# A change to a kernel

A Trainium2 kernel in raw Bass. Each change is traced through the code before it is run; then its result is given, and at the end why.

## The inputs

From the reference program:

~~~python
D_MODEL = 2048
BATCH = 1
SEQ = 512
DEPTH = 1
DEC_BATCH = 1
DEC_SEQ = 32
PAST_LEN = 512
CHUNK = 64
Q_BLOCK = 128
SB_HEAD_DIM = 128
SB_WIDTH = D_MODEL // 2
SB_HEADS = SB_WIDTH // SB_HEAD_DIM
RW_HEAD_DIM = 64
RW_WIDTH = D_MODEL // 2
RW_HEADS = RW_WIDTH // RW_HEAD_DIM
RW_DECAY_RANK = 64
RW_A_RANK = 64
RW_GATE_RANK = 128
RW_PROJ = 3 * RW_WIDTH + RW_DECAY_RANK + RW_A_RANK + RW_GATE_RANK
RW_SPLITS = [RW_WIDTH, 2 * RW_WIDTH, 3 * RW_WIDTH, 3 * RW_WIDTH + RW_DECAY_RANK,
             3 * RW_WIDTH + RW_DECAY_RANK + RW_A_RANK]
N_BRANCH = 2
IN_PROJ = 3 * SB_WIDTH + RW_PROJ + N_BRANCH * D_MODEL
IN_SPLITS = [SB_WIDTH, 2 * SB_WIDTH, 3 * SB_WIDTH, 3 * SB_WIDTH + RW_PROJ,
             3 * SB_WIDTH + RW_PROJ + D_MODEL]
PEER_HEADS = 8
PEER_NKEYS = 128
PEER_EXPERTS = PEER_NKEYS * PEER_NKEYS
PEER_QDIM = 256
PEER_HALF = PEER_QDIM // 2
PEER_TOPK = 16
PEER_TOKEN_BLOCK = 128
RMS_EPS = 1e-6
GN_EPS = 64e-5
~~~

The reference program's inputs, by name, type and shape:

~~~text
x_prompt: float32 [1, 512, 2048]
x_sample: float32 [1, 32, 2048]
cache_sb_k: float32 [1, 1, 512, 8, 128]
cache_sb_v: float32 [1, 1, 512, 8, 128]
state_rwkv_wkv: float32 [1, 1, 16, 64, 64]
state_rwkv_shift: float32 [1, 1, 1, 3328]
norm1_g: float32 [1, 2048]
w_in: float32 [1, 2048, 10496]
rw_mu: float32 [1, 3328]
rw_w0: float32 [1, 1024]
rw_w2: float32 [1, 64, 1024]
rw_a0: float32 [1, 1024]
rw_a2: float32 [1, 64, 1024]
rw_g2: float32 [1, 128, 1024]
rw_k_k: float32 [1, 1024]
rw_k_a: float32 [1, 1024]
rw_r_k: float32 [1, 16, 64]
rw_ln_g: float32 [1, 1024]
rw_ln_b: float32 [1, 1024]
w_branch_sb: float32 [1, 1024, 2048]
w_branch_rw: float32 [1, 1024, 2048]
w_out: float32 [1, 2048, 2048]
norm2_g: float32 [1, 2048]
peer_wq: float32 [1, 2048, 2048]
peer_k1: float32 [1, 128, 128]
peer_k2: float32 [1, 128, 128]
peer_u: float32 [1, 16384, 2048]
peer_v: float32 [1, 16384, 2048]
final_norm_g: float32 [2048]
~~~

## The kernel

This version passes the check below. Parts that the changes do not touch are left out, as marked.

~~~python
from contextlib import ExitStack
import numpy as np
import concourse.bass as bass
from concourse import mybir
F32 = mybir.dt.float32
F32R = mybir.dt.float32r
U32 = mybir.dt.uint32
I32 = mybir.dt.int32
ACT = mybir.ActivationFunctionType
ALU = mybir.AluOpType
AX_X = mybir.AxisListType.X
P = 128
D = 2048
KB = D // P
SEQ, DEC, PAST = 512, 32, 512
T = SEQ + DEC
H2 = T // 2
HEADS = 8
RW = 1024
PAIRS = RW // P
CH = 64
CHUNKS = SEQ // CH
# ... lines 23 to 28 left out
PH, NK, TOPK = 8, 128, 16
NEXP = NK * NK
TD = 416
# ... lines 32 to 38 left out
ZCOL = {3: 0, 1: 128, 2: 512, 0: 928}
# ... lines 40 to 43 left out
GBUF = 3
# ... lines 45 to 69 left out
class Sems:
    def __init__(self, nc, ctx):
        self.nc, self.ctx, self.known = nc, ctx, {}
    def __getitem__(self, name):
        if name not in self.known:
            self.known[name] = self.ctx.enter_context(self.nc.semaphore(name))
# ... lines 76 to 88 left out
class Stream:
    def __init__(self, S, raw, hi, lo, base=0):
        self.S, self.raw, self.hi, self.lo, self.base = S, raw, hi, lo, base
        self.loaded = [S["w_loaded0"], S["w_loaded1"]]
        self.hi_done, self.split_done, self.used = S["w_hi"], S["w_split"], S["w_used"]
    def phase(self, base):
        return Stream(self.S, self.raw, self.hi, self.lo, base)
# ... lines 96 to 99 left out
    def load(self, sp, src, c, per=0, i=0):
        sp.wait_ge(self.split_done, 2 * per * i + 2 * (self.base + c) + 2)
# ... lines 102 to 105 left out
    def split_hi(self, act, c, per=0, i=0):
        act.wait_ge(self.loaded[c % 2], per * 8 * i + 16 * ((self.base + c) // 2 + 1))
        act.wait_ge(self.used, 2 * per * i + 2 * (self.base + c) + 2)
        act.activation(self.hi[:, c % 2, :], self.raw[:, c % 2, :], ACT.Copy).then_inc(self.hi_done, 2)
    def split_lo(self, pool, c, per=0, i=0):
        pool.wait_ge(self.hi_done, 2 * per * i + 2 * (self.base + c) + 2)
        pool.tensor_tensor(self.lo[:, c % 2, :], self.raw[:, c % 2, :], self.hi[:, c % 2, :].bitcast(F32),
                           ALU.subtract).then_inc(self.split_done, 2)
    def half(self, t, c, h):
        return t[:, c % 2, :].rearrange("p (k e n) -> p k e n", k=2, e=2)[:, :, h, :]
    def split_hi_half(self, act, c, h):
        if h == 0:
            act.wait_ge(self.loaded[c % 2], 16 * ((self.base + c) // 2 + 1))
        act.wait_ge(self.used, 2 * (self.base + c) + h + 1)
        act.activation(self.half(self.hi, c, h), self.half(self.raw, c, h), ACT.Copy).then_inc(self.hi_done, 1)
    def split_lo_half(self, pool, c, h):
        pool.wait_ge(self.hi_done, 2 * (self.base + c) + h + 1)
        pool.tensor_tensor(self.half(self.lo, c, h), self.half(self.raw, c, h), self.half(self.hi, c, h).bitcast(F32),
                           ALU.subtract).then_inc(self.split_done, 1)
    def ready(self, pe, c, per=0, i=0, half=1):
        pe.wait_ge(self.split_done, 2 * per * i + 2 * (self.base + c) + 5 + half)
    def wait_used(self, eng, c, per=0, i=0, half=1):
        eng.wait_ge(self.used, 2 * per * i + 2 * (self.base + c) + 5 + half)
class Rows:
    def __init__(self, S, A, u_d, ui, uo, before, halves, per, iters, ui_slots, uo_slots):
        self.A, self.u_d, self.ui, self.uo, self.halves, self.per = A, u_d, ui, uo, halves, per
# ... lines 132 to 139 left out
        self.after = (self.first + steps // halves, self.turned0 + self.ni + steps,
                      [self.loaded0[b] + 16 * (steps // self.ni) if b < self.ni else self.loaded0[b] for b in range(4)], self.stored_at)
# ... lines 142 to 145 left out
    def load(self, sp, c, i=0):
# ... lines 147 to 156 left out
    def store(self, sp, c, i=0):
        sp.wait_ge(self.turned, self.per * i + (self.turned0 + c + 1 + self.ni))
        block = row(self.u_d, (self.per // self.halves) * i + (self.first + c // self.halves))
# ... lines 160 to 167 left out
def product(pe, pieces, w_hi, w_lo, x_hi, x_lo, blocks, first=True, last=True):
    blocks = list(range(blocks) if isinstance(blocks, int) else blocks)
    for k in blocks:
        for w, x in ((w_hi, x_hi), (w_hi, x_lo), (w_lo, x_hi)):
            for n, out in enumerate(pieces):
                a = first and k == blocks[0] and w is w_hi and x is x_hi
                z = last and k == blocks[-1] and w is w_lo
                mm = pe.matmul(out, w(k), x(k, n), start=a, stop=z)
        yield mm
def v_rows(A):
    return A["v"].rearrange("(g k p) (h n) -> g h p k n", k=2, p=P, h=2)
def build(nc, A, O):
    ctx = ExitStack()
    with ctx:
        S = Sems(nc, ctx)
        dram = lambda n, s: nc.dram_tensor(n, s, F32, kind="Internal").ap()
        gates_d = dram("gates_d", (2 * KB, P, T))
        o_d = dram("o_d", (KB, P, T))
        h_d = dram("h_d", (KB, P, T))
        g_d = dram("g_d", (GB_N, P, NK, GB_T))
        pre_d = dram("pre_d", (PRE, P, TD))
        u_d = dram("u_d", (NK, P, D))
        accs = ctx.enter_context(nc.psum_tensor("accs", [P, 4, 512], F32))
        acc = [accs[:, 2 * b:2 * b + 2, :] for b in range(2)]
        psS = ctx.enter_context(nc.psum_tensor("psS", [P, 2, 512], F32))
        psR = ctx.enter_context(nc.psum_tensor("psR", [P, 2, 512], F32))
        sball = lambda n, s, d=F32: ctx.enter_context(nc.sbuf_tensor(n, s, d))
# ... lines 195 to 201 stand in the diff
        base["experts"] = at
        with ExitStack() as front:
            sbf = lambda n, s, d=F32: front.enter_context(nc.sbuf_tensor(n, s, d))
            xh = sbf("xh", [P, KB, T], F32R)
            xl = sbf("xl", [P, KB, T], F32R)
            with ExitStack() as ctx1:
                X = ctx1.enter_context(nc.sbuf_tensor("X", [P, KB, T], F32))
                norm(nc, S, "n1", A, par, eps, psS, X, C_N1, src=lambda a, b: A["xT"][:, a:b, :], hi=xh, lo=xl, W=W,
                     ahead=[A["w_in"][0], A["w_in"][8]])
            rows = attention(nc, S, A, O, W.phase(0), [A["w_in"][48], A["w_in"][49]], acc, psS, psR, xh, xl, gates_d, o_d, u_d)
            rows = rwkv(nc, S, A, O, W.phase(base["rwkv"]), [A["w_br"][0], A["w_br"][1]], acc, psS, psR, xh, xl, par, eps, gates_d, o_d, u_d, rows)
        with ExitStack() as back:
            sbk = lambda n, s, d=F32: back.enter_context(nc.sbuf_tensor(n, s, d))
            hh, hl = sbk("hh", [P, KB, T], F32R), sbk("hl", [P, KB, T], F32R)
            load_h = lambda a, b: h_d[a:b].rearrange("k p t -> p k t")
            rows = mix(nc, S, A, W.phase(base["mix"]), [A["w_out"][0], A["w_out"][1]], acc, psS, psR, hh, hl, gates_d, o_d, u_d, rows)
            with ExitStack() as ctx2:
                X = ctx2.enter_context(nc.sbuf_tensor("X2", [P, KB, T], F32))
                out_projection(nc, S, A, W.phase(base["out"]), [A["w_q"][0], A["w_q"][1]], acc, psS, hh, hl, X, u_d, rows)
                norm(nc, S, "n2", A, par, eps, psS, X, C_N2, hi=hh, lo=hl, keep=load_h)
            IDX, GT = sbk("IDX", [P, P], U32), sbk("GT", [P, P])
# ... lines 223 to 229 stand in the diff
def norm(nc, S, tag, A, par, eps, ps, X, gain, src=None, hi=None, lo=None, out=None, W=None, ahead=(), keep=None):
    with ExitStack() as ctx:
        sb = lambda n, s, d=F32: ctx.enter_context(nc.sbuf_tensor(tag + n, s, d))
        SQ, RS, XT, ones = sb("SQ", [P, 2, T]), sb("RS", [P, T]), sb("XT", [P, 4, T]), sb("ones", [P, P])
        sem = lambda n: S[tag + n]
        block = ctx.enter_context(nc.Block())
        @block.sync
        def _(sp):
            if src is not None:
                for q in range(4):
# ... lines 240 to 242 left out
            for c, unit in enumerate(ahead):
                W.load(sp, unit, c)
            if keep is not None:
# ... lines 246 to 248 left out
            if out is not None:
# ... lines 250 to 255 left out
        def _(act):
            for k in range(0 if keep is not None else KB):
                if src is not None and k % 4 == 0:
                    act.wait_ge(sem(f"loaded{k // 4}"), 16)
                if k >= 2:
                    act.wait_ge(sem("summed"), k - 1)
                act.activation(SQ[:, k % 2, :], X[:, k, :], ACT.Square).then_inc(sem("square"), 1)
            if keep is None:
                act.wait_ge(sem("summed"), KB)
            act.wait_ge(sem("set"), 3 if tag == "n1" else 1)
            act.activation(RS[:, :].rearrange("p (h t) -> p h t", h=2), ps[:, :, 0:H2], ACT.Sqrt,
                           bias=eps[:, 0:1], scale=1.0 / D).then_inc(sem("square"), 1)
            for c in range(len(ahead)):
                W.split_hi(act, c)
            if hi is not None:
                for k in range(KB):
                    act.wait_ge(sem("scaled"), k + 2)
                    act.activation(hi[:, k, :], XT[:, k % 4, :], ACT.Copy).then_inc(sem("hi"), 1)
        def split_lo(eng, k):
            eng.wait_ge(sem("hi"), k + 1)
            eng.tensor_tensor(lo[:, k, :], XT[:, k % 4, :], hi[:, k, :].bitcast(F32), ALU.subtract).then_inc(sem(f"lo{k % 2}"), 1)
# ... lines 277 to 287 left out
        def _(pe):
# ... lines 289 to 291 left out
            for k in range(0 if keep is not None else KB):
# ... lines 293 to 296 left out
                mm.then_inc(sem("summed"), 1)
        @block.vector
        def _(dve):
# ... lines 300 to 305 left out
            dve.wait_ge(sem("square"), 1 if keep is not None else KB + 1)
            dve.reciprocal(RS[:, :], RS[:, :]).then_inc(sem("scaled"), 1)
            dve.wait_ge(sem("scaled"), 1)
            for k in range(KB + 2):
                if k < KB:
                    if k >= 4 and hi is not None:
                        dve.wait_ge(sem(f"lo{k % 2}"), (k - 4) // 2 + 1)
# ... lines 313 to 319 left out
def row(t, k):
    return t[k] if isinstance(k, int) else t[bass.ds(k, 1)].rearrange("a p n -> (a p) n")
def unit_product(pe, W, c, acc, xh, xl, per=0, i=0):
# ... lines 323 to 326 left out
def dense_product(pe, W, c, out, xh, xl, per=0, i=0):
# ... lines 328 to 331 left out
def attention(nc, S, A, O, W, ahead, acc, psS, psR, xh, xl, gates_d, o_d, u_d):
    with ExitStack() as ctx:
# ... lines 334 to 340 left out
        UI, UO = sb("at_UI", [P, 2, D]), sb("at_UO", [P, 2, D])
        TURNS = AT_ROWS // HEADS
        R = Rows(S, A, u_d, lambda b: UI[:, b, :], lambda b: UO[:, b, :], None, 1, TURNS, HEADS, 2, 2)
# ... lines 344 to 346 left out
        def z_at(kb, q0=None):
            b = bank_of[kb]
            lo = ZCOL[kb] - zcols[b].start
# ... lines 350 to 389 left out
        def _(pe):
# ... lines 391 to 393 left out
            with pe.Fori(0, HEADS) as i:
# ... lines 395 to 421 left out
                pe.transpose(psR[0:DEC, 1, 0:P], VT[:, SEQ:T], cst["ident"][:, :]).then_inc(S["vt_ready"], 1)
# ... lines 423 to 445 left out
        def _(act):
# ... lines 447 to 451 left out
            with act.Fori(0, HEADS) as i:
                act.wait_ge(S["at_o_read"], i + 1)
                act.wait_ge(S["kv_stored"], 32 * i + 16)
                for u, (dst, scale) in enumerate(((QT, SM_SCALE), (KT, 1.0), (VT, 1.0))):
                    W.wait_used(act, u, UNITS, i)
                    act.activation(dst[:, 0:T].rearrange("p (h t) -> p h t", h=2), acc[u % 2][:, :, 0:H2], ACT.Copy,
                                   scale=scale).then_inc(S["at_acc_free"], 1)
# ... lines 459 to 469 left out
                act.activation(NA[:, :], NA[:, :], ACT.Exp, scale=-1.0).then_inc(S["act_sp"], 1)
# ... lines 471 to 480 left out
                act.activation(VTM[0:DEC, 4, :], psR[0:DEC, 1, 0:P], ACT.Copy).then_inc(S["vtm_evac"], 1)
# ... lines 482 to 490 left out
            act.wait_ge(S["kv_stored"], 32 * HEADS + 16)
            act.wait_ge(S["gate_stored"], 16 * HEADS + 16)
            act.wait_ge(S["o_stored"], 16 * HEADS + 16)
        @block.vector
        def _(dve):
# ... lines 496 to 498 left out
            with dve.Fori(0, HEADS) as i:
# ... lines 500 to 503 left out
                for n, b in enumerate("ABC"):
                    ch(dve.scalar_tensor_tensor(SPL[:, zcols[b]], zbank[b], 0.0, NA[:, zcols[b]], ALU.max, ALU.add), wait=False)
# ... lines 506 to 523 left out
def rwkv(nc, S, A, O, W, ahead, acc, psS, psR, xh, xl, par, eps, gates_d, o_d, u_d, before):
    with ExitStack() as ctx:
# ... lines 526 to 546 left out
        LTR, MTR = sb("LTR", [P, 9, 2, CH]), sb("MTR", [P, 9, 2, CH])
# ... lines 548 to 550 left out
        UO = sb("rw_UO", [P, 2, D // 2])
# ... lines 552 to 555 left out
        TURNS = 2 * RW_ROWS // PAIRS
        R = Rows(S, A, u_d, lambda b: (LTR.rearrange("p a b n -> p (a b n)"), MTR.rearrange("p a b n -> p (a b n)"),
# ... lines 558 to 619 left out
        def _(pe):
# ... lines 621 to 634 left out
            with pe.Fori(0, PAIRS) as i:
                def gates():
# ... lines 637 to 703 left out
                for n, slots in ((4, range(0, 4)), (5, range(4, 8)), (6, (8,))):
                    slot(n)
                    pass_waits()
                    at = 256 if n == 6 else 0
# ... lines 708 to 801 left out
                last = chain + CHUNKS
# ... lines 803 to 818 left out
        def _(act):
# ... lines 820 to 824 left out
            def evacuate(c, per, i, ready):
# ... lines 826 to 828 left out
                act.activation(EX[:, S0 + 1:S0 + 1 + DEC], acc[c % 2][:, 1, SEQ - H2:H2], ACT.Copy).then_inc(S["rw_acc_free"], 1)
# ... lines 830 to 839 left out
            def gate(i, u):
# ... lines 841 to 843 left out
                act.activation(both(GB[:, :]), acc[c % 2][:, :, 0:H2], ACT.Sigmoid).then_inc(S["rw_acc_free"], 1)
                act.wait_ge(S["rw_acc_free"], UNITS * i + c + 3)
                act.dma_start(gates_d[bass.ds(3 * i + GATE0 + u, 1)].rearrange("a p n -> (a p) n"), GB[:, :]).then_inc(S["rw_gate_stored"], 16)
            with act.Fori(0, PAIRS) as i:
# ... lines 848 to 859 left out
                act.activation(PP[:, :], CC[:, :], ACT.Exp, scale=-KAPPA).then_inc(S["rw_decay"], 1)
                act.activation(SG[:, :], SG[:, :], ACT.Exp, scale=-KAPPA).then_inc(S["rw_decay"], 1)
                act.wait_ge(S["rw_decay"], 4 * i + 1)
                act.activation(CC[:, :], CC[:, :], ACT.Exp, scale=KAPPA).then_inc(S["rw_decay"], 1)
# ... lines 864 to 866 left out
                act.activation(T1[:, :], KM[:, 0:E], ACT.Square, scale=col("k_k")).then_inc(S["rw_square"], 1)
# ... lines 868 to 871 left out
                for t in range(5):
                    act.wait_ge(S["rw_tm"], 5 * i + t + 1)
                    if t == 0:
                        for b in (2, 3):
                            act.wait_ge(R.stored[b], 64 * (TURNS // 4) * i + (R.stored0[b] + 64 * (TURNS // 4) + 64))
# ... lines 877 to 887 left out
                act.activation(both(SG[:, :]), psS[:, :, 0:EH], ACT.Sqrt, bias=eps[:, 1:2],
                               scale=1.0 / CH).then_inc(S["rw_s_free"], 1)
# ... lines 890 to 892 left out
                act.dma_start(o_d[bass.ds(HEADS + i, 1), :, 0:SEQ].rearrange("a p n -> (a p) n"), RM[:, 0:SEQ]).then_inc(S["rw_stored"], 16)
                act.dma_start(o_d[bass.ds(HEADS + i, 1), :, SEQ:T].rearrange("a p n -> (a p) n"), RM[:, S0:S0 + DEC]).then_inc(S["rw_stored"], 16)
# ... lines 895 to 898 left out
            act.wait_ge(S["rw_gate_stored"], 48 * PAIRS + 16)
            act.wait_ge(S["rw_stored"], 64 * PAIRS + 32)
        @block.vector
        def _(dve):
# ... lines 903 to 913 left out
            def mix(ch, dst, mu, at, ready):
# ... lines 915 to 922 left out
            with dve.Fori(0, PAIRS) as i:
# ... lines 924 to 990 left out
                rs(dve.tensor_tensor(tt18, tt18, over(eye, 18), ALU.add), wait=False)
# ... lines 992 to 1016 left out
                for q in range(2):
                    ps = ready(p + 5 + q)
                    o = chunks(AR[:, 1, 0:SEQ], q)
                    rs(dve.tensor_tensor(o, o, slots(ps[:, 0:256], 4), ALU.add), wait=False)
                    read(dve.tensor_copy(chunks(AR[:, 0, 0:SEQ], q), slots(ps[:, 256:512], 4)))
                for q in range(2):
                    ps = ready(p + 7 + q)
                    rs(dve.tensor_tensor(DI[:, q:8:2, :], slots(ps[:, 0:256], 4), over(eye, 4), ALU.add), wait=False)
# ... lines 1025 to 1030 left out
                rs(dve.tensor_tensor(AR[:, 1, smp], AR[:, 1, smp], ps[:, 0:DEC], ALU.add), wait=False)
                rs(dve.tensor_copy(AR[:, 0, smp], ps[:, 64:64 + DEC]), wait=False)
                rs(dve.tensor_tensor(DI[:, 8, :], ps[:, 128:192], eye, ALU.add), wait=False)
# ... lines 1034 to 1036 left out
                for c in range(CHUNKS):
                    ps = ready(chain + c)
                    if c == 0:
                        rs(dve.scalar_tensor_tensor(SF[:, :], ps[:, CH:2 * CH], send, K0[:, 8, :], ALU.mult, ALU.add), wait=False)
                        rs(dve.tensor_tensor(YY[:, S0:S0 + DEC], ps[:, 2 * CH:2 * CH + DEC], AR[:, 0, S0:S0 + DEC], ALU.add), wait=False)
# ... lines 1042 to 1050 left out
                dve.scalar_tensor_tensor(both(T1[:, :]), psS[:, :, 0:EH], -1.0 / CH, both(YY[:, :]), ALU.mult,
                                         ALU.add).then_inc(S["rw_s_free"], 1)
# ... lines 1053 to 1060 left out
def mix(nc, S, A, W, ahead, acc, psS, psR, mh, ml, gates_d, o_d, u_d, before):
    with ExitStack() as ctx:
# ... lines 1063 to 1065 left out
        N = 2
        flat_of = OF.rearrange("p a t -> p (a t)")
        part = lambda n: lambda b: flat_of[:, n * (D // 2):(n + 1) * (D // 2)]
        R = Rows(S, A, u_d, part(0), part(1), before, 2, N, KB // N, 1, 1)
# ... lines 1070 to 1073 left out
        def _(sp):
# ... lines 1075 to 1078 left out
            def block_pair(i, last):
                for u in range(N):
                    sp.wait_ge(S["mx_sum"], N * i + u + 1)
                    for g in range(2):
                        sp.dma_start(G[:, u, g, :], row(gates_d, N * i + u + KB * g)).then_inc(S[f"mx_gates{u}"], 16)
# ... lines 1084 to 1124 left out
        def _(dve):
# ... lines 1126 to 1131 left out
            with dve.Fori(0, KB // N) as i:
                for u in range(N):
# ... lines 1134 to 1140 left out
                    dve.tensor_tensor(MX[:, u, :], g[:, 0, :], g[:, 1, :], ALU.add).then_inc(S["mx_sum"], 1)
# ... lines 1142 to 1147 left out
def out_projection(nc, S, A, W, ahead, acc, psS, mh, ml, X, u_d, before):
    with ExitStack() as ctx:
        sb = lambda n, s, d=F32: ctx.enter_context(nc.sbuf_tensor(n, s, d))
        SQ, ones = sb("wo_SQ", [P, 2, T]), sb("wo_ones", [P, P])
        UI, UO = sb("wo_UI", [P, 3, D]), sb("wo_UO", [P, 3, D])
        N = 2
        R = Rows(S, A, u_d, lambda b: UI[:, b, :], lambda b: UO[:, b, :], before, 1, 3, KB // N, 3, 3)
# ... lines 1155 to 1208 left out
        def _(dve):
# ... lines 1210 to 1214 left out
            with dve.Fori(0, KB // N) as i:
                for u in range(N):
# ... lines 1217 to 1220 left out
                    dve.tensor_tensor(h, acc[u][:, :, 0:H2], h, ALU.add).then_inc(S["wo_sum"], 1)
def retrieval(nc, S, A, W, ahead, acc, psS, psR, hh, hl, IT, IDX, GT, pre_d):
    with ExitStack() as ctx:
# ... lines 1224 to 1227 left out
        V, I = sb("V", [P, 5, 2, TOPK]), sb("I", [P, 5, 2, TOPK], U32)
# ... lines 1229 to 1235 left out
        N = 2
# ... lines 1237 to 1244 left out
        def _(sp):
# ... lines 1246 to 1253 left out
            def blocks(i, last):
                for u in range(2):
                    W.load(sp, ahead[u] if last else row(A["u"], N * i + u + 2), U0 + u + 2, N, i)
                for u in range(2):
                    sp.wait_ge(S["tk_q"], N * i + U0 + u + 3)
                    sp.dma_start(row(pre_d, N * i + u), GEL[:, u, :]).then_inc(S[f"tk_kept{u}"], 16)
# ... lines 1260 to 1262 left out
            for u in range(2):
                sp.wait_ge(S[f"tk_kept{u}"], 16 * (TAIL // 2) + 16)
# ... lines 1265 to 1304 left out
        def _(act):
# ... lines 1306 to 1310 left out
            with act.Fori(0, PH) as i:
                for u in range(N):
                    W.wait_used(act, u, N, i)
                    act.activation(halves(QT[:, u, :]), acc[u][:, :, 0:H2], ACT.Copy).then_inc(S["tk_q"], 1)
# ... lines 1315 to 1320 left out
            def blocks(i):
                for u in range(2):
                    W.wait_used(act, U0 + u, N, i)
                    act.wait_ge(S[f"tk_kept{u}"], 16 * i + 16)
                    act.activation(GEL[:, u, :], acc[u][:, 0, 0:TD], ACT.Gelu).then_inc(S["tk_q"], 1)
# ... lines 1326 to 1338 left out
        def _(dve):
# ... lines 1340 to 1347 left out
            with dve.Fori(0, PH) as i:
# ... lines 1349 to 1368 left out
                for t in range(5):
                    n = rows(t)
                    add = dve.tensor_tensor(ca[0:n, t], V[0:n, t, 0, :].unsqueeze(2).to_broadcast([n, TOPK, TOPK]),
# ... lines 1372 to 1374 left out
                best16(lambda t: CA[0:rows(t), t, :], lambda t: CA2[0:rows(t), t, :], best,
                       lambda t, n: POS[0:rows(t), t, eight(n)], list(range(5)))
# ... lines 1377 to 1381 left out
                row = iota[:, 0:TOPK].unsqueeze(1).to_broadcast([P, TOPK, TOPK])
                for u, o in ((0, CA), (1, CA2)):
                    for t in range(5):
                        o3 = o[:, t, :].rearrange("p (k a) -> p k a", a=TOPK)
                        eq = dve.tensor_tensor(o3, PHF[:, t, u, :].unsqueeze(2).to_broadcast([P, TOPK, TOPK]), row, ALU.is_equal)
# ... lines 1387 to 1394 left out
                for u, o in ((0, CA), (1, CA2)):
                    got = dve.tensor_reduce(OUT[:, u, :, bass.ds(i, 1), :].rearrange("p t a k -> p t (a k)"),
                                            o.rearrange("p t (k a) -> p t k a", a=TOPK), AX_X, ALU.add)
# ... lines 1398 to 1401 left out
            flat = [P, 5 * PH, TOPK]
# ... lines 1403 to 1407 left out
            dve.tensor_reduce(total, g, AX_X, ALU.add).then_inc(S["tk_gate"], 1)
            dve.wait_ge(S["tk_gate"], 2)
            dve.reciprocal(total, total).then_inc(S["tk_gate"], 1)
            dve.wait_ge(S["tk_gate"], 3)
            dve.tensor_tensor(g, g, total.unsqueeze(2).to_broadcast(flat), ALU.mult).then_inc(S["tk_gate"], 1)
            picked = lambda a: OUT[:, a, 3].rearrange("p h k -> p (h k)")
            dve.scalar_tensor_tensor(IDX[:, :], picked(0), float(NK), picked(1), ALU.mult, ALU.add)
            dve.wait_ge(S["tk_gate"], 4)
            dve.tensor_copy(GT[:, :], picked(2)).then_inc(S["tk_gather"], 1)
# ... lines 1417 to 1424 stand in the diff
        iota = sb("gm_iota", [P, P])
        ONE = sb("ONE", [P, 3, 4, 2, P])
        STG = sb("STG", [P, 2, NK, GB_T])
        GEL = sb("GEL", [P, 2, TD])
        QUADS, N = GB_T // 4, 4
        STEPS = [2, 2, 3, 2, 3, 2, 3, 2, 3, 2, 3, 2, 3]
        ITER = GB_N // 2
        MIDDLE = QUADS // 2
        bank = lambda q: (psS, psR)[q % 4 // 2][:, q % 2, :]
# ... lines 1434 to 1437 left out
        def _(sp):
            sp.dma_start(iota[:, :], A["cst"][:, CST_AT["iota"][0]:CST_AT["iota"][0] + P]).then_inc(S["gm_cst"], 16)
            def token_block(i, par, last):
                for u in range(2):
                    c = 2 * par + u
                    W.load(sp, ahead[u] if last else row(A["u"], N * i + c + 2 + TAIL), c + 2, N, i)
                for u in range(2):
                    c = 2 * par + u
                    sp.wait_ge(S["gm_gelu"], N * i + c + 3)
                    sp.dma_start(row(pre_d, N * i + c + TAIL), GEL[:, u, :]).then_inc(S[f"gm_kept{u}"], 16)
                sp.wait_ge(S["gm_evac"], QUADS * (2 * i + par + 1) + 4)
                sp.dma_start(g_d[bass.ds(2 * i + par, 1)].rearrange("a p n t -> (a p) (n t)"),
# ... lines 1450 to 1455 left out
            for n in range(2):
                sp.wait_ge(S[f"gm_stored{n}"], 16 * ITER + 16)
                sp.wait_ge(S[f"gm_kept{n}"], 16 * GB_N + 16)
# ... lines 1459 to 1464 left out
        def _(dve):
            dve.wait_ge(S["gm_cst"], 16)
            with dve.Fori(0, GB_N) as i:
# ... lines 1468 to 1475 left out
        def _(pe):
            pe.sem_inc(S["gm_summed"], 3)
            with pe.Fori(0, ITER) as i:
# ... lines 1479 to 1486 left out
                for par in range(2):
                    for q in range(QUADS):
# ... lines 1489 to 1493 left out
                        for _ in range(STEPS[q]):
                            next(background)
                next(background, None)
        @block.scalar
        def _(act):
# ... lines 1499 to 1503 left out
            def token_block(i, par):
                def unit_done(u):
                    c = 2 * par + u
                    W.wait_used(act, c, N, i)
                    act.wait_ge(S[f"gm_kept{u}"], 16 * (2 * i + par) + 16)
                    act.activation(GEL[:, u, :], acc[c % 2][:, 0, 0:TD], ACT.Gelu).then_inc(S["gm_gelu"], 1)
                    W.split_hi(act, c + 2, N, i)
                act.wait_ge(S[f"gm_stored{par}"], 16 * i + 16)
                for q in range(QUADS):
# ... lines 1513 to 1515 left out
                    if q == MIDDLE:
                        unit_done(0)
                unit_done(1)
# ... lines 1519 to 1521 left out
def experts(nc, S, A, W, accs, psS, psR, H, load_h, hh, hl, IDX, GT, g_d, pre_d, u_d):
    with ExitStack() as ctx:
        sb = lambda n, s, d=F32: ctx.enter_context(nc.sbuf_tensor(n, s, d))
        G = sb("Ge", [P, 2, GB_N, 2, GB_T])
        GE = sb("GE", [P, 2, TD])
        chi, clo = sb("chi", [P, 2, 2, TD], F32R), sb("clo", [P, 2, 2, TD], F32R)
        R, Y = sb("R", [P, GBUF, D]), sb("Y", [P, D])
        HD, identr = sb("HD", [P, P]), sb("identr", [P, P], F32R)
        GROUPS = NK // 2
        N = 8
        v_units = v_rows(A)
# ... lines 1533 to 1550 stand in the diff
        def _(sp):
            def u_unit(c, i, k):
                W.load(sp, row(A["u"], k), c, N, i)
            def v_unit(c, i, group, half, per=N):
                src = v_units[group, half] if isinstance(group, int) else v_units[bass.ds(group, 1), half].rearrange("g p k n -> (g p) k n")
                W.load(sp, src, c, per, i)
            def gates(group, slot, count):
                sp.wait_ge(S["ex_coef"], count)
                src = g_d.rearrange("b p n t -> p b n t")
                if isinstance(group, int):
                    a = src[:, :, 2 * group:2 * group + 2, :]
                else:
                    a = src[:, :, bass.ds(2 * group, 2), :]
                sp.dma_start(G[:, slot].rearrange("p b n t -> p b (n t)"), a.rearrange("p b n t -> p b (n t)")).then_inc(S[f"ex_gates{slot}"], 16)
            def kept(group):
                for k in range(2):
                    sp.wait_ge(S["ex_gelu"], 2 * group + k + 1)
                    sp.dma_start(GE[:, k, :], row(pre_d, 2 * group + k)).then_inc(S[f"ex_kept{k}"], 16)
            a, w = CST_AT["ident"]
# ... lines 1570 to 1585 stand in the diff
                        W.load(sp, A["u"][PRE + h], C0 + h)
            with sp.Fori(0, FIRST // 2 - 1) as i:
                first_groups(i)
            first_groups(FIRST // 2 - 1, True)
            def groups(i, part=2):
                g = FIRST + 2 * i
                u_unit(C0 + 2, i, 2 * g + 2)
                u_unit(C0 + 3, i, 2 * g + 3)
                gates(g + 1, 1, 2 * g + 2)
                v_unit(C0 + 4, i, g, 0)
                v_unit(C0 + 5, i, g, 1)
                if part == 2:
                    u_unit(C0 + 6, i, 2 * g + 4)
                    u_unit(C0 + 7, i, 2 * g + 5)
                    gates(g + 2, 0, 2 * g + 4)
                c = C0 + (8 if part == 2 else 6)
                v_unit(c, i, g + 1, 0)
                v_unit(c + 1, i, g + 1, 1)
# ... lines 1604 to 1607 left out
        def _(pool):
            issued = [0]
            def gather(count):
                for _ in range(count):
                    n = issued[0]
                    if n == len(gathers):
                        return
                    kind, s = gathers[n]
                    pool.wait_ge(S["gx_done"], n + 1)
                    pool.indirect_dma_start(R[:, n % GBUF, :], None, u_d.rearrange("m e d -> (m e) d") if kind == "u" else A["v"],
                                            bass.IndirectOffsetOnAxis(IDX[:, s:s + 1], 0)).then_inc(S[f"gx_loaded{n % GBUF}"], 16)
                    issued[0] += 1
            def lo(c, h):
                if c < UNITS:
                    W.split_lo_half(pool, c, h)
# ... lines 1623 to 1661 stand in the diff
                    mm.then_inc(W.used, 1)
            def v_products(c, i, par, half, group, per=N):
# ... lines 1664 to 1681 stand in the diff
            for k in range(KB):
                for q in range(4):
                    out, one = accs[:, q, 32 * k:32 * k + 32], identr[:, 32 * q:32 * q + 32]
                    pe.matmul(out, hh[:, k, TD:T], one, start=k == 0, stop=False, skip_group_check=True)
                    mm = pe.matmul(out, hl[:, k, TD:T], one, start=False, stop=True, skip_group_check=True)
            mm.then_inc(S["ex_x"], 1)
            u_products(C0 + 1, 0, PRE + 1)
            def groups(i, part=2):
                g = FIRST + 2 * i
                u_products(C0 + 2, i, 2 * g + 2)
                u_products(C0 + 3, i, 2 * g + 3)
                v_products(C0 + 4, i, 0, 0, g)
                v_products(C0 + 5, i, 0, 1, g)
                if part == 2:
                    u_products(C0 + 6, i, 2 * g + 4)
                    u_products(C0 + 7, i, 2 * g + 5)
                else:
                    pe.wait_ge(S["gx_done"], GBUF + len(gathers))
                    for k in range(KB):
                        mm = pe.transpose(accs[:, k // 4, k % 4 * P:(k % 4 + 1) * P], Y[:, k * P:(k + 1) * P], identr[:, :].bitcast(F32))
                    mm.then_inc(S["ex_yt"], 1)
                c = C0 + (8 if part == 2 else 6)
                v_products(c, i, 1, 0, g + 1)
                v_products(c + 1, i, 1, 1, g + 1)
# ... lines 1706 to 1709 left out
        def _(act):
            act.sem_inc(S["ex_gelu"], 2)
            act.wait_ge(S["ex_cst"], 16)
            act.activation(identr[:, :], Y[:, 0:P], ACT.Copy).then_inc(S["ex_ident"], 1)
            def kept(count):
                g, k = count // 2, count % 2
                act.wait_ge(S[f"ex_kept{k}"], 16 * g + 16)
                act.wait_ge(S["ex_coef"], count + 1)
                act.activation(u_bank(count), GE[:, k, :], ACT.Copy).then_inc(S["ex_gelu"], 1)
            def coef_hi(count):
                act.wait_ge(S["ex_prod"], count + 1)
                act.activation(chi[:, count // 2 % 2, count % 2, :], u_bank(count), ACT.Copy).then_inc(S["ex_chi"], 1)
# ... lines 1722 to 1736 stand in the diff
                        a = act.activation(HD[:, m:m + 1], HD[:, m:m + 1], ACT.Copy, scale=GT[:, m:m + 1])
                    a.then_inc(S["gx_coef"], 1)
            for count in range(2):
                kept(count)
# ... lines 1741 to 1772 stand in the diff
            dve.sem_inc(S["ex_added"], 4)
            dve.sem_inc(S["gx_done"], GBUF)
            dve.wait_ge(S["ex_ident"], 1)
            def scale(count):
                par, k = count // 2 % 2, count % 2
                if k == 0:
                    dve.wait_ge(S[f"ex_gates{par}"], 16 * (count // 4) + 16)
                dve.wait_ge(S["ex_gelu"], count + 3)
                x = u_bank(count).rearrange("p (b t) -> p b t", b=GB_N)
                dve.tensor_tensor(x, x, G[:, par, :, k, :], ALU.mult).then_inc(S["ex_prod"], 1)
            def coef_lo(count):
# ... lines 1784 to 1791 stand in the diff
                        dve.wait_ge(S["ex_v"], 12 * group + 6 * half + d - d // 4 + 1)
# ... lines 1793 to 1813 stand in the diff
                        dve.wait_ge(S["gx_done"], GBUF + gathers.index(("v", x - 1)) + 1)
                        dve.scalar_tensor_tensor(Y[:, :], r, HD[:, x:x + 1], Y[:, :], ALU.mult, ALU.add).then_inc(S["gx_done"], 1)
            def coefficients(g):
                for count in (2 * g, 2 * g + 1):
                    scale(count)
                for count in (2 * g, 2 * g + 1):
                    coef_lo(count)
            coefficients(0)
            for g in range(FIRST):
# ... lines 1823 to 1849 stand in the diff
                dve.tensor_tensor(h, accs[:, b, :].rearrange("p (k t) -> p k t", k=4), h, ALU.add)
            add(0, UNITS - 2, GROUPS - 1)
            add(1, UNITS - 1, GROUPS - 1)
def layout(x):
    c = np.ascontiguousarray
    f = lambda a: np.asarray(a)
    def blocks(w):
        k, n = w.shape
        return c(w.reshape(k // P, P, n // P, P).transpose(2, 1, 0, 3).reshape(n // P, P, k))
    def cols(v):
        return v.reshape(-1, P).T
    A = {}
# ... lines 1862 to 1865 left out
    A["cv"] = c(f(x["cache_sb_v"])[0, 0].reshape(4, P, HEADS, P).transpose(2, 1, 0, 3))
    w2a2 = np.concatenate([f(x["rw_w2"])[0], f(x["rw_a2"])[0]], axis=0)
    A["lora"] = c(np.stack([w2a2, f(x["rw_g2"])[0]], axis=1).reshape(P, 2, PAIRS, P).transpose(2, 0, 1, 3))
    A["s0T"] = c(f(x["state_rwkv_wkv"])[0, 0].transpose(0, 2, 1).reshape(PAIRS, P, CH))
    mu = f(x["rw_mu"])[0]
    per = {"mu_r": mu[0:RW], "mu_k": mu[RW:2 * RW], "mu_v": mu[2 * RW:3 * RW], "w0": x["rw_w0"][0],
           "a0": x["rw_a0"][0], "k_k": x["rw_k_k"][0], "k_a": x["rw_k_a"][0],
           "r_k": f(x["rw_r_k"])[0].reshape(-1), "ln_g": x["rw_ln_g"][0], "ln_b": x["rw_ln_b"][0]}
    pairs = np.stack([cols(f(per[n])) for n in PAR], axis=2).reshape(P, PAIRS * NPAR)
# ... lines 1875 to 1885 left out
OUTS = {"kT": (HEADS, P, T), "vT": (HEADS, P, T), "wkvp": (PAIRS, P, CH), "wkvs": (PAIRS, P, CH), "shift": (P, 26, 2), "yT": (P, KB, T)}
def kernel(**inputs):
# ... lines 1888 to 1891 left out
    A = {n: nc.dram_tensor("in_" + n, a.shape, F32, kind="ExternalInput").ap() for n, a in arrays.items()}
    O = {n: nc.dram_tensor("out_" + n, s, F32, kind="ExternalOutput").ap() for n, s in OUTS.items()}
# ... lines 1894 to 1902 left out
~~~

## The check

Each version is built for the chip and then run in the instruction-level simulator with its race detector on. The run must end, and the outputs must be finite and agree with the reference within bounds. A version can fail by a data race, a semaphore race, a deadlock, NaN or inf, wrong values, a read of memory that it has not written, or a refusal by the build. The simulator fills memory that was never written with NaN and refuses most reads of bytes that still belong to an earlier tile.

## Change 1, to the kernel above

~~~diff
--- before.py
+++ after.py
@@ -195,7 +195,7 @@
         par = sball("par", [P, NCOL])
         eps = sball("eps", [P, 2])
         W = Stream(S, sball("raw", [P, 2, D]), sball("whi", [P, 2, D], F32R), sball("wlo", [P, 2, D], F32R))
-        counts = {"attention": 4 * HEADS, "rwkv": 6 * PAIRS + 2, "mix": KB, "out": KB, "retrieval": 2 * PH + TAIL, "gates": PRE - TAIL}
+        counts = {"attention": 4 * HEADS, "rwkv": 6 * PAIRS + 2, "mix": KB, "out": KB, "retrieval": 2 * PH + TAIL, "gates": 2 * GB_N}
         base, at = {}, 0
         for name, count in counts.items():
             base[name], at = at, at + count
@@ -223,7 +223,7 @@
             with ExitStack() as picks:
                 IT = picks.enter_context(nc.sbuf_tensor("IT", [P, 3, TD], F32))
                 retrieval(nc, S, A, W.phase(base["retrieval"]), [A["u"][TAIL], A["u"][TAIL + 1]], acc, psS, psR, hh, hl, IT, IDX, GT, pre_d)
-                gate_matrix(nc, S, A, W.phase(base["gates"]), [v_rows(A)[0, 0], v_rows(A)[0, 1]], acc, psS, psR, hh, hl, IT, g_d, pre_d)
+                gate_matrix(nc, S, A, W.phase(base["gates"]), [A["u"][PRE - 2], A["u"][PRE - 1]], acc, psS, psR, hh, hl, IT, g_d, pre_d)
             H = sbk("H", [P, KB, T])
             experts(nc, S, A, W.phase(base["experts"]), accs, psS, psR, H, load_h, hh, hl, IDX, GT, g_d, pre_d, u_d)
             norm(nc, S, "nf", A, par, eps, psS, H, C_NF, out=O["yT"])
@@ -1417,8 +1417,9 @@
             dve.wait_ge(S["tk_gather"], 1)
 GB_T = 52
 GB_N = TD // GB_T
-TAIL = 8
-PRE = TAIL + 2 * GB_N
+TAIL = 10
+START = 2
+PRE = TAIL + 2 * GB_N + START
 def gate_matrix(nc, S, A, W, ahead, acc, psS, psR, hh, hl, IT, g_d, pre_d):
     with ExitStack() as ctx:
         sb = lambda n, s, d=F32: ctx.enter_context(nc.sbuf_tensor(n, s, d))
@@ -1533,18 +1534,22 @@
         block = ctx.enter_context(nc.Block())
         FIRST = PRE // 2
         ITER = (GROUPS - FIRST) // 2 - 1
-        C0 = 2 * FIRST
+        C0 = START + 2 * FIRST
         UNITS = C0 + 2 + N * ITER + 6
         u_bank = lambda c: psS[:, c % 2, 0:TD]
-        v_bank = lambda d, per: psR[:, d % 2, 0:TD] if per == N else accs[:, d % 4, 0:TD]
+        v_banks = [psR[:, 0, 0:TD], psR[:, 1, 0:TD], psS[:, 0, 0:TD]]
+        v_bank = lambda d, per: v_banks[d % 3] if per == N else accs[:, d % 4, 0:TD]
+        early = R[:, 2, 0:2 * TD].rearrange("p (k t) -> p k t", k=2)
         gathers, phases = [], []
         dotted = summed = 0
         for j in range(GROUPS - FIRST):
-            known = dotted
-            nv = min(known - summed, 2 + j % 2 if dotted < P else 5)
-            nu = min(5 - nv, P - dotted)
-            phases.append((dotted, nu, summed, nv, len(gathers)))
-            gathers += [("v", summed + n) for n in range(nv)] + [("u", dotted + n) for n in range(nu)]
+            in_u, in_v = 4, 2 if j else 0
+            nv = min(dotted - summed, 3 if dotted < P else in_u + in_v)
+            nu = min(in_u + in_v - nv, P - dotted)
+            us, vs = [("u", dotted + n) for n in range(nu)], [("v", summed + n) for n in range(nv)]
+            order = us[:1] + vs + us[1:]
+            phases.append((order[:in_u], order[in_u:], len(gathers)))
+            gathers += order
             dotted, summed = dotted + nu, summed + nv
         assert dotted == P and summed == P, (dotted, summed)
         @block.sync
@@ -1570,16 +1575,23 @@
             kept(0)
             gates(0, 0, 1)
             sp.dma_start(Y[:, 0:P], A["cst"][:, a:a + w]).then_inc(S["ex_cst"], 16)
+            for h in range(2):
+                v_unit(2 + h, 0, 0, h)
+            for k in range(START):
+                sp.wait_ge(S["ex_early"], k + 1)
+                sp.dma_start(row(pre_d, PRE - START + k), early[:, k, :]).then_inc(S["ex_early_kept"], 16)
             def first_groups(i, last=False):
+                if last:
+                    sp.wait_ge(S["ex_early_kept"], 16 * START)
                 kept(2 * i + 1)
                 gates(2 * i + 1, 1, 4 * i + 2)
                 for h in range(2):
-                    v_unit(2 + h, i, 2 * i + 1, h, 4)
+                    v_unit(START + 2 + h, i, 2 * i + 1, h, 4)
                 if not last:
                     kept(2 * i + 2)
                     gates(2 * i + 2, 0, 4 * i + 4)
                     for h in range(2):
-                        v_unit(4 + h, i, 2 * i + 2, h, 4)
+                        v_unit(START + 4 + h, i, 2 * i + 2, h, 4)
                 else:
                     gates(FIRST, 0, 2 * FIRST)
                     for h in range(2):
@@ -1623,39 +1635,33 @@
             for c in range(2, C0 + 2):
                 for h in range(2):
                     lo(c, h)
-                if c == 2:
+                if c == 6:
+                    pool.wait_ge(S["ex_early_kept"], 16 * START)
                     gather(GBUF)
-            gather(1)
-            lo(C0 + 2, 0)
-            gather(1)
-            lo(C0 + 2, 1)
-            gather(1)
-            lo(C0 + 3, 0)
-            gather(1)
-            lo(C0 + 3, 1)
-            gather(1)
-            for g in range(FIRST, GROUPS - 1):
-                c = C0 + 2 + 4 * (g - FIRST) + 2
-                gather(1)
-                lo(c, 0)
-                gather(1)
-                lo(c, 1)
-                gather(1)
-                lo(c + 1, 0)
-                gather(1)
-                lo(c + 1, 1)
-                gather(1)
-                for n in range(2):
-                    for h in range(2):
-                        lo(c + 2 + n, h)
+            for j, (in_u, in_v, _) in enumerate(phases):
+                c = C0 + 2 if j == 0 else C0 + 4 * j
+                for h in range(4):
+                    lo(c + h // 2, h % 2)
+                    gather(1 if h < len(in_u) else 0)
+                if j == 0:
+                    continue
+                lo(c + 2, 0)
+                gather(1 if in_v else 0)
+                lo(c + 2, 1)
+                lo(c + 3, 0)
+                gather(len(in_v) - 1 if in_v else 0)
+                lo(c + 3, 1)
             assert issued[0] == len(gathers)
         @block.tensor
         def _(pe):
-            def u_products(c, i, count):
-                pe.wait_ge(S["ex_coef"], count + 1)
+            def u_products(c, i, count=None):
+                if count is not None:
+                    pe.wait_ge(S["ex_coef"], count + 1)
+                    if c % 2 == 0:
+                        pe.wait_ge(S["ex_added"], 8 * count - 13)
                 for h in range(2):
                     W.ready(pe, c, N, i, h)
-                    for mm in product(pe, [u_bank(c)], lambda k: W.hi[:, c % 2, k * P:(k + 1) * P], lambda k: W.lo[:, c % 2, k * P:(k + 1) * P],
+                    for mm in product(pe, [psR[:, c % 2, 0:TD] if count is None else u_bank(c)], lambda k: W.hi[:, c % 2, k * P:(k + 1) * P], lambda k: W.lo[:, c % 2, k * P:(k + 1) * P],
                                       lambda k, n: hh[:, k, 0:TD], lambda k, n: hl[:, k, 0:TD],
                                       [*range(4 * h, 4 * h + 4), *range(4 * h + 8, 4 * h + 12)], first=h == 0, last=h == 1):
                         pass
@@ -1664,18 +1670,23 @@
                 if half == 0:
                     pe.wait_ge(S["ex_coef"], 2 * group + 4)
                 for d in range(8):
-                    n = 16 * group + 8 * half + d
+                    at = 8 * half + d
+                    n = 16 * group + at
                     if d % 4 == 0:
                         W.ready(pe, c, per, i, d // 4)
-                    pe.wait_ge(S["ex_added"], n + (3 if per == N else 1))
+                    if per == N and at == 2 and not (isinstance(group, int) and group == GROUPS - 1):
+                        pe.wait_ge(S["ex_coef"], 2 * group + 5)
+                    pe.wait_ge(S["ex_added"], n + 1 if per != N else n + 2 if at >= 3 else n - at + 4)
                     w = lambda t: lambda k: t[:, c % 2, k * 1024 + d * P:k * 1024 + (d + 1) * P]
                     x = lambda t: lambda k, n: t[:, par, k, :]
-                    for mm in product(pe, [v_bank(d, per)], w(W.hi), w(W.lo), x(chi), x(clo), 2):
+                    for mm in product(pe, [v_bank(at, per)], w(W.hi), w(W.lo), x(chi), x(clo), 2):
                         pass
                     mm.then_inc(W.used if d % 4 == 3 else S["ex_v"], 1)
+            for k in range(START):
+                u_products(k, 0)
             with pe.Fori(0, FIRST // 2) as i:
                 for c in range(4):
-                    v_products(c, i, c // 2, c % 2, 2 * i + c // 2, 4)
+                    v_products(START + c, i, c // 2, c % 2, 2 * i + c // 2, 4)
             u_products(C0, 0, PRE)
             pe.wait_ge(S["ex_added"], 16 * FIRST + 4)
             pe.wait_ge(S["ex_ident"], 1)
@@ -1722,15 +1733,19 @@
             def unit_done(c, gelu=False):
                 if c + 2 < UNITS:
                     W.split_hi_half(act, c + 2, 0)
+                if c < START:
+                    W.wait_used(act, c)
+                    act.activation(early[:, c, :], psR[:, c, 0:TD], ACT.Gelu).then_inc(S["ex_early"], 1)
                 if gelu:
                     W.wait_used(act, c)
                     act.activation(u_bank(c), u_bank(c), ACT.Gelu).then_inc(S["ex_gelu"], 1)
                 if c + 2 < UNITS:
                     W.split_hi_half(act, c + 2, 1)
             def gather_gelu(j):
-                s, n, _, nv, at = phases[j]
-                if n:
-                    act.wait_ge(S["gx_done"], GBUF + at + nv + n)
+                dots = [x for kind, x in phases[j][0] + phases[j][1] if kind == "u"]
+                if dots:
+                    s, n = dots[0], len(dots)
+                    act.wait_ge(S["gx_done"], GBUF + gathers.index(("u", dots[-1])) + 1)
                     act.activation(HD[:, s:s + n], HD[:, s:s + n], ACT.Gelu).then_inc(S["gx_gelu"], 1)
                     act.wait_ge(S["gx_gelu"], j + 1)
                     for m in range(s, s + n):
@@ -1741,32 +1756,32 @@
             act.wait_ge(S["ex_gates0"], 16)
             for q in range(4):
                 act.dma_start(H[:, 4 * q:4 * q + 4, :], load_h(4 * q, 4 * q + 4)).then_inc(S[f"ex_h{q}"], 16)
+            unit_done(0)
             for count in range(2):
                 coef_hi(count)
+            unit_done(1)
             for g in range(FIRST):
                 if g + 1 < FIRST:
                     for count in (2 * g + 2, 2 * g + 3):
                         kept(count)
                     for count in (2 * g + 2, 2 * g + 3):
                         coef_hi(count)
-                unit_done(2 * g)
-                unit_done(2 * g + 1)
+                unit_done(START + 2 * g)
+                unit_done(START + 2 * g + 1)
             unit_done(C0, True)
             coef_hi(PRE)
             unit_done(C0 + 1, True)
+            gather_gelu(0)
+            coef_hi(PRE + 1)
             for g in range(FIRST, GROUPS - 1):
                 c = C0 + 2 + 4 * (g - FIRST)
-                coef_hi(2 * g + 1)
                 unit_done(c, True)
-                if g == FIRST:
-                    gather_gelu(0)
                 coef_hi(2 * g + 2)
                 unit_done(c + 1, True)
+                coef_hi(2 * g + 3)
                 unit_done(c + 2)
+                unit_done(c + 3)
                 gather_gelu(g + 1 - FIRST)
-                if g == GROUPS - 2:
-                    coef_hi(2 * g + 3)
-                unit_done(c + 3)
         @block.vector
         def _(dve):
             dve.sem_inc(S["ex_coef"], 2)
@@ -1784,8 +1799,8 @@
                 par, k = count // 2 % 2, count % 2
                 dve.wait_ge(S["ex_chi"], count + 1)
                 dve.tensor_tensor(clo[:, par, k, :], u_bank(count), chi[:, par, k, :].bitcast(F32), ALU.subtract).then_inc(S["ex_coef"], 1)
-            def add(half, c, group, per=N):
-                for d in range(8):
+            def add(half, c, group, per=N, at=0, to=8):
+                for d in range(at, to):
                     if per != N and d % 4 == 0:
                         dve.wait_ge(S[f"ex_h{2 * half + d // 4}"], 16)
                     if d % 4 < 3:
@@ -1793,21 +1808,18 @@
                     else:
                         W.wait_used(dve, c, half=d // 4)
                     h = H[:, 8 * half + d, 0:TD]
-                    dve.tensor_tensor(h, v_bank(d, per), h, ALU.add).then_inc(S["ex_added"], 1)
+                    dve.tensor_tensor(h, v_bank(8 * half + d, per), h, ALU.add).then_inc(S["ex_added"], 1)
             def rows_of(j, a, b):
-                s, nu, t, nv, at = phases[j]
-                for m in range(a, min(b, nu + nv)):
+                in_u, in_v, at = phases[j]
+                for m, (kind, x) in list(enumerate(in_u + in_v))[a:b]:
                     n = at + m
                     r = R[:, n % GBUF, :]
                     dve.wait_ge(S[f"gx_loaded{n % GBUF}"], 16 * (n // GBUF) + 16)
-                    if m >= nv:
-                        x = s + m - nv
+                    if kind == "u":
                         dve.tensor_tensor_reduce(r, r, accs.rearrange("p b n -> p (b n)"), 1.0, 0.0, ALU.mult, ALU.add,
                                                  HD[:, x:x + 1]).then_inc(S["gx_done"], 1)
                     else:
-                        x = t + m
-                        if m == 0:
-                            dve.wait_ge(S["gx_coef"], 1 + max(p for p in range(j) if phases[p][1] and phases[p][0] <= t + nv - 1))
+                        dve.wait_ge(S["gx_coef"], 1 + next(p for p in range(j) if ("u", x) in phases[p][0] + phases[p][1]))
                         if x == 0:
                             dve.tensor_scalar(Y[:, :], r, HD[:, 0:1], None, ALU.mult).then_inc(S["gx_done"], 1)
                             continue
@@ -1823,27 +1835,29 @@
                 if g + 1 < FIRST:
                     coefficients(g + 1)
                 for h in range(2):
-                    add(h, 2 * g + h, g, 4)
+                    add(h, START + 2 * g + h, g, 4)
             scale(PRE)
             dve.wait_ge(S["ex_x"], 1)
             rows_of(0, 0, 1)
             coef_lo(PRE)
-            rows_of(0, 1, 5)
+            rows_of(0, 1, 4)
+            scale(PRE + 1)
+            coef_lo(PRE + 1)
             for g in range(FIRST, GROUPS - 1):
                 j, c = g + 1 - FIRST, C0 + 2 + 4 * (g - FIRST)
-                scale(2 * g + 1)
-                rows_of(j, 0, 1)
-                coef_lo(2 * g + 1)
-                rows_of(j, 1, 3)
+                rows_of(j, 0, 3)
                 scale(2 * g + 2)
                 rows_of(j, 3, 4)
                 coef_lo(2 * g + 2)
+                scale(2 * g + 3)
+                add(0, c + 2, g, to=2)
+                coef_lo(2 * g + 3)
+                add(0, c + 2, g, at=2, to=5)
                 rows_of(j, 4, 5)
-                add(0, c + 2, g)
-                if g == GROUPS - 2:
-                    scale(2 * g + 3)
-                    coef_lo(2 * g + 3)
-                add(1, c + 3, g)
+                add(0, c + 2, g, at=5)
+                add(1, c + 3, g, to=2)
+                rows_of(j, 5, 6)
+                add(1, c + 3, g, at=2)
             dve.wait_ge(S["ex_yt"], 1)
             for b in range(4):
                 h = H[:, 4 * b:4 * b + 4, TD:T]
~~~

### Trace

1. Hunks in order.
- `counts["gates"]` becomes `2 * GB_N` = 16; the units ahead of `gate_matrix` become `A["u"][PRE-2]` and `A["u"][PRE-1]`.
- `TAIL` 10, `START` 2, `PRE` 28: sizes of `pre_d` and of the retrieval phase.
- `C0 = START + 2*FIRST`; `v_banks` are psR0, psR1, psS0; `early` lies in `R[:, 2]`; `phases` is a new schedule.
- sync: `v_unit(2+h)`, stores of `early`, shifted unit numbers.
- gpsimd: first gathers move to c == 6; gathers follow `phases`.
- tensor: early `u_products`, new `ex_added` and `ex_coef` waits.
- scalar: `early` Gelu, `gather_gelu`, new `coef_hi` places.
- vector: partial `add`, `rows_of` by kind, new order.

2. Counts. FIRST = 14, ITER = 50//2 - 1 = 24, C0 = 30, UNITS = 30+2+192+6 = 230. Needed: 2 early u units, 128 v units, 100 later u units, which is 230. Retrieval covers u 0..9, `gate_matrix` covers 10..25 (last row 4*3+3+10 = 25), early covers 26 and 27. `pre_d` has 28 rows, each written once. All phase counts are even (32, 50, 16, 16, 26, 16), so slot parity holds. The block loops of retrieval are left out; the printed `16 * (TAIL // 2) + 16` follows TAIL.

3. Unit numbers on sync. Group 0 is units 2,3. Trip i loads group 2i+1 at units 4i+4+h and group 2i+2 at 4i+6+h, equal to START+2g+h. The last trip, i=6, gives group 13 at 28,29, then u 28,29 at C0 = 30,31. The tensor engine uses `START + c` with per 4, the same numbers; `unit_done(START + 2*g)` and `add(h, START + 2*g + h, ...)` agree.

4. Can the early part deadlock or race? Units 0,1 were split as ahead units. PE runs u 0 into psR0. ACT `unit_done(0)` needs unit 2 loaded, and sync loads 2 and 3 before waiting on `ex_early`. ACT then writes `early`, then `coef_hi(0)`, `coef_hi(1)`; PE's group 0 waits `ex_coef` 4, which needs both. No cycle. psR is not written again until group 14, since per 4 uses accs; that comes after ACT's later `coef_hi` results, so the Gelu read is ordered.

5. `early` against the gathers. The two stores total 32 on `ex_early_kept`. Pool waits 32 before gather 2 writes `R[:, 2]`; sync waits 32 before `kept(13)` reads rows 26,27. Only the full total is used, as the Trainium skill's DMA page requires; partial counts say nothing about landed bytes. The lines hold. 832 of 2048 columns are used, so there is no overrun.

6. Phases by hand. j=0: nv 0, nu 4; (dotted, summed) = (4,0). j=1: nv 3, nu 3; (7,3), order u,v,v,v | u,u. j=20 starts at 61 dotted, 57 summed and ends 64, 60. j=42 starts at 127, 123: nv 3, nu 1, ending 128, 126. j=43: nv 2, ending 128, 128. Later phases are empty. The assertion holds and there are 256 gathers. Every phase 0..42 has dots, so `gx_gelu` j+1 and `gx_coef` 1+p count correctly. Each v row's p is below j because nv is bounded by `dotted - summed` at the phase start.

7. Gathers. Gather n waits `gx_done` n+1; with the initial 3, that means row n-3 is finished, so its slot is free. Pool issues 3 first, then one per row of a phase, and returns at 256. In phase j>0, gather position m needs row m. Rows 3, 4 and 5 are loaded by positions 0, 1 and 2, placed after `lo(c,0)`, `lo(c,1)` and `lo(c+1,0)`. Those need the hi splits in ACT's unit_done for this group's two u units. DVE row 3 precedes `coef_lo(2g+2)`, but its split half comes before the Gelu in `unit_done(c)`, so it does not wait on that coefficient. Position 5 needs row 5 and sits before `lo(c+3,1)`; DVE reaches row 5 after adds 8 and 9, which need only `lo(c+1,0)` on the current v unit. Closed.

8. Is psS0 safe as a v bank? at = 2,5,8,11,14 use it. Before at=2, `ex_coef >= 2*group+5`: initial 2 plus coefficients 0..2g+2 is 2g+5, so ACT and DVE are done with u result 2g+2. For at >= 3, `ex_added >= n+2` is initial 4 plus n-2 adds, meaning n-3 is added, the last user of that bank. For at < 3, n-at+4 means all earlier groups are added. Next u result 2g+4 waits 8(2g+4)-13 = 16g+19, exactly at=14 of group g (16g+15+4). With g=14: 243 and 243. At count 28 the wait is 211, reached during the first groups; at 30 it is 227, within their 228. Group 63 has no next u result; its half-0 wait of `ex_coef` 130 covers all 128 coefficients. The PSUM page's bank × quadrant rule is met: ACT and DVE work on psS1 while PE may write psS0.

9. Accumulation flags. A start clears bits over a whole bank, and now u and v groups share psS0. The u product issues both halves before any v product, and every v product completes its two k blocks before another starts. No group is open across another in that bank.

10. Steady group on DVE, g=14: rows 0..2, `scale(30)`, row 3, `coef_lo(30)`, `scale(31)`, adds 0,1, `coef_lo(31)`, adds 2..4. `scale(31)` needs ACT's `unit_done(c+1, True)`, after `coef_hi(30)`, which needs `scale(30)`: met. `coef_hi(31)` precedes `unit_done(c+2)`, whose v half needs adds; adds 2..4 follow `coef_lo(31)`. PE's at=2 needs `coef_lo(30)`, already past. PE at=3 needs add 0 and at=4 needs add 1, done before `coef_lo(31)`. No cycle. PE's u 32 needs add 14 of group 14, independent of u 32.

11. Startup of this part. `rows_of(0,0,1)` needs `ex_x`; PE gives it after u C0 and 228 adds. Row 3 needs gather 3, which needs row 0 and `lo(C0+2,0)`; ACT splits that in `unit_done(C0, True)`. `gather_gelu(0)` waits rows 0..3, which DVE runs before `scale(29)`, and `coef_hi(29)` follows. A middle v row of phase j can wait `gather_gelu(j-1)`; ACT reaches it after group uses that DVE's preceding adds enable. Met.

12. chi, clo and gates. `scale(2g+2)` follows all adds of group g-1 on DVE, so PE has finished reading that parity before ACT and DVE rewrite it. Gate slots: load of g+1 waits 2g+2, meaning coefficients through 2g-1 are done; correct with FIRST even.

13. End. g=62: ACT units 224..227 split through 229; pool j=49 splits 226..229. DVE scales 126 and 127, then adds groups 62 and 63 with `v_bank(8*half+d)`, matching PE's `at`. `ex_v` and `used` counts are unaffected by splitting `add` into ranges. `ex_yt` waits `gx_done` 259 = 3+256.

14. No fault remains in the printed lines. The riskiest access is the v product into psS0; `pe.wait_ge(S["ex_coef"], 2 * group + 5)` closes it on entry, and `8 * count - 13` on exit. The residual doubt is the left-out retrieval loops with TAIL = 10. The forecast is a pass.

Verdict before the run: it passes the check (chance of passing: 83 in 100).

### Result

The version passed the check. It also gave the right result on a Trainium2 chip.

## Why change 1 passed

A near version deadlocked:

~~~text
DeadlockException: Deadlock detected!
simulate(): machine quiescent with 17 timeline(s) still parked — deadlock:
  core 0 I-12074: parked on SemWait { wait: SyncWait { sync_type: semaphore, id: 221, ant_name: Some("ex_coef"), wait_mode: sem_ge_imm, wait_value: Some(131), wait_reg: None }, receive_overhead_ns: 12 }
  core 0 I-17558: parked on SemWait { wait: SyncWait { sync_type: semaphore, id: 232, ant_name: Some("ex_v"), wait_mode: sem_ge_imm, wait_value: Some(759), wait_reg: None }, receive_overhead_ns: 7 }
[cut]
~~~

From that version to this one:

~~~diff
--- before.py
+++ after.py
@@ -1675,5 +1675,5 @@
                     if d % 4 == 0:
                         W.ready(pe, c, per, i, d // 4)
-                    if per == N and at == 2:
+                    if per == N and at == 2 and not (isinstance(group, int) and group == GROUPS - 1):
                         pe.wait_ge(S["ex_coef"], 2 * group + 5)
                     pe.wait_ge(S["ex_added"], n + 1 if per != N else n + 2 if at >= 3 else n - at + 4)
~~~

The risky choice is adding `psS[:, 0, 0:TD]` to `v_banks`, because the u results and coefficients also use that bank. Three waits keep it safe:
- At entry, `pe.wait_ge(S["ex_coef"], 2 * group + 5)` makes PE wait until coefficient 2g+2 has left psS0.
- Between v products, the `ex_added` wait leaves the bank's last user added.
- On exit, `8 * count - 13` holds the next even u result until add 14 of the group.

Group 63 needs the exemption. `ex_coef` starts at 2 and receives 128 increments, so it ends at 130. The near version asked for 2*63+5 = 131, which is the value in its message. PE parked there before product 2 of group 63. The other wait, `ex_v` 759 = 12*63 + 2 + 1, is DVE's add of that same product. The exemption `group == GROUPS - 1` removes this impossible wait. It costs no protection, because the half-0 wait `2 * group + 4` is already 130 and so covers every coefficient. Groups inside the hardware loop are not ints but reach only 61. These counts come from the code and match the message.

The trace in hindsight. The forecast was right. Step 8 decided it: it found the entry and exit waits on psS0 and saw that 130 already covers group 63. It did not quote the exempting condition or compute the 131 that would have hung. Step 11 is false in "after u C0 and 228 adds": the wait value is 228, but `ex_added` starts at 4, so it means 224 adds. The doubt over the left-out retrieval loops with TAIL = 10, named in steps 2 and 14, is settled by the pass for this version, and the chip run also gave the right result.

To carry over. When a wait looks ahead to the next group's coefficient, compute its value for the last group against the semaphore's initial value plus all increments; if it must be skipped there, check that another wait still protects the shared bank.
